# A change to a kernel

A Trainium2 kernel in raw Bass. Each change is traced through the code before it is run; then its result is given, and at the end why.

## The inputs

From the reference program:

~~~python
D_MODEL = 1024
BATCH = 1
SEQ = 256
DEPTH = 1
HEAD_DIM = 64
FOX_HEADS = 8
DIFF_HEADS = 4
FOX_WIDTH = FOX_HEADS * HEAD_DIM
DIFF_WIDTH = DIFF_HEADS * 2 * HEAD_DIM
MIX_WIDTH = FOX_WIDTH + DIFF_WIDTH
IN_WIDTH = 3 * FOX_WIDTH + FOX_HEADS + 3 * DIFF_WIDTH
D_FF = ((8 * D_MODEL // 3 + 255) // 256) * 256
BLOCK_Q = 128
EPS = 1e-6
PLE_DIM = 256
SGU_CHUNK = 128
SGU_GROUPS = 8
SGU_WIDTH = D_MODEL
SGU_GROUP_DIM = SGU_WIDTH // SGU_GROUPS
ATT_HEADS = 16
ATT_WIDTH = ATT_HEADS * HEAD_DIM
MOBA_BLOCK = 256
MOBA_TOPK = 3
Q_CHUNK = 64
REL_BUCKETS = 32
REL_MAX_DIST = 1024
D_FF_2 = 4 * D_MODEL
SPLITS = (SGU_WIDTH, SGU_WIDTH, ATT_WIDTH, ATT_WIDTH, ATT_WIDTH, D_MODEL, D_MODEL)
IN_COLS = sum(SPLITS)
_gather_blocks = jax.vmap(jax.vmap(lambda blocks, idx: blocks[idx]))
_drawn_inputs = setup_inputs
def setup_inputs(seed=0):
    out = dict(first_inputs(seed))
    for name, value in second_inputs(seed + 1).items():
        if name != "x":
            out[name + "_2"] = value
    return out
def setup_inputs(seed=0):
    import zlib
    import numpy as np
    out = dict(_drawn_inputs(seed))
    spreads = {}
    factors = {'ln1_g': 8.0,
     'ln2_g': 8.0,
     'b_f': 8.0,
     'fox_qk_g': 8.0,
     'diff_qk_g': 8.0,
     'diff_lam': 3.128,
     'diff_norm_g': 25.732,
     'ln_v_g_2': 41.912,
     'ln_v_b_2': 64.0,
     'norm_ple_g_2': 200.0,
     'norm_mix_g_2': 8.0,
     'b_sgu_spatial_2': 8.0,
     'rel_bias_2': 27.093,
     'norm_ffn_g_2': 8.0,
     'p_2': 8.0,
     'w_ple_gate_2': 8.0,
     'w_ple_proj_2': 8.0}
    for name, (base, spread) in spreads.items():
        noise = np.random.default_rng([zlib.crc32(name.encode()), seed]).standard_normal(out[name].shape)
        drawn = base * np.exp(spread * noise) if base else spread * noise
        out[name] = __import__('jax').numpy.asarray(drawn.astype(out[name].dtype))
    for name, factor in factors.items():
        out[name] = (out[name] * factor).astype(out[name].dtype)
    return out
~~~

## The kernel

This version passes the check below. Parts that the changes do not touch are left out, as marked.

~~~python
from contextlib import ExitStack
from math import exp as _exp
import numpy as np
import concourse.bass as bass
from concourse import mybir
F32 = mybir.dt.float32
F32R = mybir.dt.float32r
ALU = mybir.AluOpType
ACT = mybir.ActivationFunctionType
AX = mybir.AxisListType.X
P = 128
D = 1024
S = 256
TB = S // P
KC = D // P
HD = 64
FOX, DIFF, MOBA = 8, 4, 16
GATE = HD + FOX
W = 512
DFF = 2816
DFF2 = 4096
EPS = 1e-6
MASKED = -1e30
BUCKETS = 32
LAM_INIT = 0.8 - 0.6 * _exp(0.0)
SKEW = 384
RAW, SPL = 5, 3
STAGE = 19820
C_ID, C_MASK, C_ALIBI, C_HOT = 0, 128, 384, 1408
C_ALL = C_HOT + SKEW
V_LN1, V_B1, V_LN2, V_MIX, V_FFN, V_PLE, V_BS, V_QK, V_DN = 0, 8, 24, 32, 40, 48, 56, 64, 68
V_ALL = 69
V_EARLY = V_LN2
V_C = V_ALL + 3
PAIRS = FOX // 2 + DIFF + MOBA // 2
FOX_P, DIFF_P = FOX // 2, DIFF
BETWEEN = {"fox": (2, 1, 1, 2, 2), 1: (2, 1, 1, 2, 1), 2: (2, 1, 1, 1, 1), 3: (2, 0, 1, 1, 1),
           "diff": (2, 0, 1, 0, 1), 7: (1, 0, 1, 0, 1),
           "moba": (2, 0, 1, 0, 1), 8: (2, 0, 1, 0, 0), 15: (2, 1, 1, 0, 1)}
def kind_of(u):
    return "fox" if u < FOX_P else "diff" if u < FOX_P + DIFF_P else "moba"
def plan():
    tiles, slabs, order = [], [], []
    def tile(name, n, chunks, operand, width=W):
        tiles.append(dict(name=name, n=n, K=chunks, operand=operand, width=width))
        return len(tiles) - 1
    def slab(T, weight, col, k0, chunks=4, width=W):
        s = len(slabs)
        slabs.append(dict(weight=weight, row=k0 * P, chunks=chunks, col=col, cols=width))
        return [("piece", dict(T=T, k=k0 + j, slab=s, off=j * width, first=j == 0, last=j == chunks - 1))
                for j in range(chunks)]
    def whole(name, n, weight, col, operand, width=W):
        T = tile(name, n, KC, operand, width)
        return slab(T, weight, col, 0, 4, width) + slab(T, weight, col, 4, 4, width) + [("evac", T)]
    def long(name, n, weight, operand, chunks):
        T = tile(name, n, chunks, operand)
        out = []
        for k0 in range(0, chunks, 4):
            out += slab(T, weight, n * W, k0, min(4, chunks - k0))
        return out + [("evac", T)]
    def halves(name, weight, col, operand, ahead, between, after=()):
        Ts = [tile(name, n, KC, operand) for n in range(2)]
        out = slab(Ts[0], weight, col, 0) + ahead + slab(Ts[1], weight, col + W, 0) + between
        for n, T in enumerate(Ts):
            out += slab(T, weight, col + n * W, 4) + [("evac", T)] + (after[n] if after else [])
        return out
    def insert(items, *at):
        out = list(items)
        for pos, steps in sorted(at, reverse=True, key=lambda x: x[0]):
            out[pos:pos] = steps
        return out
    def attention(us, filler, late=()):
        filler = list(filler)
        def fill(n):
            out = []
            while n > 0 and filler:
                it = filler.pop(0)
                out.append(it)
                n -= it[0] in ("piece", "ada")
            while filler and filler[0][0] not in ("piece", "ada"):
                out.append(filler.pop(0))
            return out
# ... lines 83 to 105 left out
    def turns(kind, n, pairs):
        return [("turn", (kind, n, h)) for h in pairs]
    def parts(kind, n, pairs):
        return [("part", (kind, n, h)) for h in pairs]
    ada = [("ada", j) for j in range(3 * KC)]
    fox = [tile("fox", n, KC, "h") for n in range(2)]
    def column(j):
        return [("col", j), ("part0", j)]
    def rows(j):
        return [("chunk", j), ("rows", j)]
    early = [("split", None)]
# ... lines 117 to 123 left out
            order += {KC - 4: [("setup", 0)], KC - 3: early + [("relbias", 0)]}.get(j, [])
        elif j == KC - 2:
            order += [pair[0], *early, ("vectors", 0)]
            second = pair[1]
        else:
            order += [pair[0], ("evac", fox[0]), second, pair[1], ("evac", fox[1])]
    order += early + [("fgate", 0), ("unit", 0), ("logf", 0), ("unit", 1)]
    now = whole("fox", 2, "w_in", 2 * W, "h")
    order += insert(now, (4, early), (6, [("heads", 0)]))
    tail = []
    for n in range(3):
        tail += whole("diff", n, "w_in", 3 * W + FOX + n * W, "h")
    tail = insert(tail, (11, [("unit", 2)]), (20, [("unit", 3)]), (23, ada[8:10]))
    wo = [tile("w_out", n, KC, "mix") for n in range(2)]
# ... lines 138 to 149 left out
        width = min(W, DFF - n * W)
# ... lines 151 to 200 left out
            held = tiles[it[1]["T"]]["name"] == "w_out" and it[1]["k"] == 4 and tiles[it[1]["T"]]["n"] == 1
# ... lines 202 to 212 left out
TILES, SLABS, ORDER, TURNS = plan()
assert [p["slab"] for kind, p in ORDER if kind == "piece" and p["first"]] == list(range(len(SLABS)))
LAST_SLAB = {p["T"]: p["slab"] for kind, p in ORDER if kind == "piece"}
STREAM = [it for it in ORDER if it[0] in ("split", "ada", "chunk")]
STREAM_AT = {it: n for n, it in enumerate(STREAM)}
def transfers(it):
    return 2 if it[0] == "chunk" else 1
def spread(ap, n):
    return bass.AP(tensor=ap.tensor, offset=ap.offset, ap=[list(d) for d in ap.ap] + [[0, n]])
def backwards(ap):
    d = [list(x) for x in ap.ap]
    step, n = d[-1]
    return bass.AP(tensor=ap.tensor, offset=ap.offset + step * (n - 1), ap=d[:-1] + [[-step, n]])
def twice(ap):
    d = [list(d) for d in ap.ap]
    return bass.AP(tensor=ap.tensor, offset=ap.offset, ap=[d[0], [0, TB], d[1]])
def slabs_before(step, operand):
    n = 0
    for it in ORDER:
        if it == step:
            return n
        if it[0] == "piece" and it[1]["last"] and TILES[it[1]["T"]]["operand"] == operand:
            n = it[1]["slab"] + 1
    raise ValueError(step)
def turned_head(u, i):
    k = kind_of(u)
    if k == "fox":
        return 2 * u + i
    if k == "diff":
        return FOX + u - FOX_P
    return FOX + DIFF + 2 * (u - FOX_P - DIFF_P) + i
def pair_of_turned(j):
    if j < FOX:
        return j // 2
    if j < FOX + DIFF:
        return FOX_P + j - FOX
    return FOX_P + DIFF_P + (j - FOX - DIFF) // 2
def build(nc, A, out):
    ctx = ExitStack()
    with ctx:
        def sem(name):
            return ctx.enter_context(nc.semaphore(name))
        def sb(name, shape, dt=F32, where=None):
            return (where or ctx).enter_context(nc.sbuf_tensor(name, shape, dt))
        PS = ctx.enter_context(nc.psum_tensor("PS", [P, 8, W], F32))
        skew = nc.dram_tensor("skew_dram", [MOBA, SKEW], F32, kind="Internal")
        g_dram = nc.dram_tensor("g_dram", [2, D], F32, kind="Internal")
        whi = sb("whi", [P, SPL, 4 * W], F32R)
        wlo = sb("wlo", [P, SPL, 4 * W], F32R)
# ... lines 262 to 270 left out
        AB = sb("AB", [P, 4, KC], F32, g)
# ... lines 272 to 295 left out
        _ = sb("setup_space", [P, 1472], F32, gg)
# ... lines 297 to 299 left out
        _ = sb("relrow_space", [P, 1024], F32, gg)
# ... lines 301 to 335 left out
        pp = sb("pp", [P, TB, D], F32, g)
        gfin = sb("gfin", [P, D], F32, g)
        fin = sb("fin", [P, TB, D], F32, g)
        thp = sb("thp", [P, 2, TB, W], F32, g)
        g.close()
        _ = sb("stage_space", [P, STAGE])
# ... lines 342 to 353 left out
        expo = sb("expo", [P, 16])
# ... lines 355 to 358 left out
        nss = sb("nss", [P, 6, TB, 2])
        nrs = sb("nrs", [P, 6, TB])
        nrs2 = sb("nrs2", [P, 6, TB])
# ... lines 362 to 368 left out
        rows_done = sem("rows_done")
        ada_used = sem("ada_used")
        gemm_done = sem("gemm_done")
# ... lines 372 to 412 left out
        sums_made = sem("sums_made")
        norm_rs = sem("norm_rs")
# ... lines 415 to 458 left out
        x_done = sem("x_done")
# ... lines 460 to 464 left out
        ple_th = sem("ple_th")
# ... lines 466 to 484 left out
        p_ps = sem("p_ps")
        p_hi = sem("p_hi")
        p_lo = sem("p_lo")
        pp_in = sem("pp_in")
        gfin_in = sem("gfin_in")
        out_made = sem("out_made")
        out_done = sem("out_done")
        act_step = sem("act_step")
        dve_step = sem("dve_step")
        pool_step = sem("pool_step")
        def slab_view(t, slot, s):
            m = SLABS[s]
            return t[:, slot, 0:m["chunks"] * m["cols"]]
        def home(s):
            return (s // 2 % SPL, s % 2) if s < KC else ((s - KC // 2) % SPL, 0)
        def split_view(t, s):
            slot, half = home(s)
            return t[:, slot, half * 2 * W:half * 2 * W + SLABS[s]["chunks"] * SLABS[s]["cols"]]
        def slabs_under(s):
            slot, half = home(s)
            under = [e for e in range(s) if home(e)[0] == slot and (e >= KC or s >= KC or home(e)[1] == half)]
            return under[-1] + 1 if under else 0
        def landed(eng, it):
            n = STREAM_AT[it]
            eng.wait_ge(raw_in[n % RAW], 16 * sum(transfers(STREAM[m]) for m in range(n % RAW, n + 1, RAW)))
            return n % RAW
        def bank0(T):
            return 2 * (T % 2)
        def tile_ps(T):
            return PS[:, bank0(T):bank0(T) + TB, 0:TILES[T]["width"]]
        def complete(eng, T):
            if T == 0:
                eng.wait_ge(first_done, 1)
            else:
                eng.wait_ge(gemm_done, LAST_SLAB[T] + 1)
        def by_rows(T):
            return TILES[T]["name"] in ("w_out", "ple") and TILES[T]["n"] == 1
        def rows_complete(eng, T, t):
            if by_rows(T) and t == 0:
                eng.wait_ge(rows_done, 1 if TILES[T]["name"] == "w_out" else 2)
            else:
                complete(eng, T)
        def tile_readers(T):
            name, n = TILES[T]["name"], TILES[T]["n"]
            if name in ("fox", "diff"):
                j = n + (0 if name == "fox" else 3)
                return [(tok_in, j + 1)] + ([(sq_in, n + 1 + (0 if name == "fox" else 2))] if n < 2 else [])
            if name in ("q", "k", "vatt"):
                return [(tok2_in, 2 * ("q", "k", "vatt").index(name) + n + 1)]
            if name in ("w_out2", "ff2"):
                return [(x_done, 2 * ((4 if name == "w_out2" else 6) + n + 1))]
            if name in ("w_out", "down"):
                return [(scaled, 2 * ((0 if name == "w_out" else 2) + n + 1))]
            s, before = {"gate": (r_in, 0), "up": (hid_in, 0), "v": (v_in, 0), "u": (u_in, 0), "ga": (ga_th, 0),
                         "gb": (gb_in, 0), "ff1": (relu_in, 0), "ple_proj": (pp_in, 0), "ple": (ple_th, 0)}[name]
            return [(s, before + n + 1)]
        def turn_bank(q):
            return 4 + (q % 4 if q >= 2 else q % 2)
        def chunk_bank(j):
            return 6 + j % 2
        def row_of(j):
            return mod[:, 0, j % 2 * 256:(j % 2 + 1) * 256]
# ... lines 547 to 560 left out
        def is_affine(key):
            return key[0] == "norm" and key[1] == 1
        def affine(key):
            h = 2 * (key[2] % 2)
            return affb[:, h:h + 2, :]
        def gain_of(key, c):
            kind, n, h = key
            if kind == "norm" and n >= 2:
                v = (V_MIX, V_FFN, V_PLE)[n - 2] + 2 * h + c
                return col[:, v:v + 1]
            if kind == "diff":
                return col[:, V_ALL + 2:V_ALL + 3]
            return 0.5 if kind == "merge" else None
        def heads_of(u):
            k = kind_of(u)
            if k == "moba":
                c = (u - FOX_P - DIFF_P) * P
                return tok2[:, 0, :, c:c + P], tok2[:, 1, :, c:c + P], 0.125, 1.0, (tok2_in, 4)
            j = 0 if k == "fox" else 3
            c = (u if k == "fox" else u - FOX_P) * P
            gq, gk = (V_ALL, V_QK + 1) if k == "fox" else (V_ALL + 1, V_QK + 3)
            return (tok1[:, j, :, c:c + P], tok1[:, j + 1, :, c:c + P],
                    col[:, gq:gq + 1], col[:, gk:gk + 1], (qk_ready, 2 if k == "fox" else 4))
        def scores_sb(u):
            return (sc2 if kind_of(u) == "moba" else sc1)[:, u % 2]
        def probs_T(u):
            return pt2 if kind_of(u) == "moba" else pt1
        def heads_bank(u):
            return 7 if kind_of(u) == "moba" else 4
        def probs_bank(u, n):
            return (4, 6)[n] if kind_of(u) == "moba" else 6
        def squares_of(n, t, h):
            if n in (3, 4):
                return mod[:, t, :]
            return (None, xnb, xnb, None, None, fin)[n][:, t, h * W:(h + 1) * W]
        NSETUP = 6
        NROWS = 10
        QB = ((0, P), (P, 3 * P))
        block = ctx.enter_context(nc.Block())
        @block.sync
        def _(sp):
            for n, it in enumerate(STREAM):
                if it == ("chunk", 0):
                    sp.dma_start(x[:, :, :], A["x"][0].rearrange("(t p) d -> p t d", p=P)).then_inc(x_in, 16)
                elif it == ("split", 4):
                    for name, v in (("ln2_g", V_LN2), ("norm_mix_g_2", V_MIX), ("norm_ffn_g_2", V_FFN),
                                    ("norm_ple_g_2", V_PLE)):
                        sp.dma_start(vec[v:v + KC, :], A[name].rearrange("a (r q) -> (a r) q", q=P)).then_inc(vec_in, 16)
                    sp.dma_start(vec[V_BS:V_BS + KC, :], A["b_sgu_spatial_2"][0]).then_inc(vec_in, 16)
                elif it == ("split", 3):
                    for name, r in (("fox_qk_g", V_QK), ("diff_qk_g", V_QK + 2)):
                        for h in range(2):
                            sp.dma_start(vec[r:r + 2, h * HD:(h + 1) * HD], A[name][0]).then_inc(vec_in, 16)
                    sp.dma_start(vec[V_DN:V_DN + 1, :], A["diff_norm_g"]).then_inc(vec_in, 16)
                elif it == ("split", 2):
                    for r in (0, HD):
                        sp.dma_start(wfg[:, :, r:r + FOX], A["w_in"][0, :, 3 * W:3 * W + FOX].rearrange("(c p) h -> p c h", p=P)
                                     ).then_inc(gate_w_in, 16)
                if n >= RAW:
                    kind, i = STREAM[n - RAW]
                    if kind == "ada":
                        sp.wait_ge(ada_used, i - KC + 1)
                    elif kind == "chunk":
                        sp.wait_ge(rows_ps, i + 1)
                    else:
                        sp.wait_ge(lo_made, i + 1)
                if it[0] == "chunk":
                    dst = raw[:, n % RAW, :].rearrange("p (k a c) -> p k a c", k=KC, a=2)
                    for a in range(2):
                        c = a * D + it[1] * P
                        sp.dma_start(dst[:, :, a, :], A["w_ada"][0, :, c:c + P].rearrange("(k p) c -> p k c", p=P)
                                     ).then_inc(raw_in[n % RAW], 16)
                    continue
                if it[0] == "ada":
                    pack, k = divmod(it[1], KC)
                    w, dst = A["w_ada"], raw[:, n % RAW, :]
                    src = w[0, k * P:(k + 1) * P, pack * 4 * W:(pack + 1) * 4 * W]
                else:
                    m = SLABS[it[1]]
                    src = A[m["weight"]][0, m["row"]:m["row"] + m["chunks"] * P,
                                         m["col"]:m["col"] + m["cols"]].rearrange("(c p) n -> p c n", p=P)
                    dst = slab_view(raw, n % RAW, it[1]).rearrange("p (c n) -> p c n", c=m["chunks"])
                sp.dma_start(dst, src).then_inc(raw_in[n % RAW], 16)
            for n in range(2 * TB):
                t, h = divmod(n, 2)
                sp.wait_ge(out_made, n + 1)
                sp.dma_start(out[0, t * P:(t + 1) * P, h * W:(h + 1) * W], fin[:, t, h * W:(h + 1) * W]
                             ).then_inc(out_done, 16)
            sp.wait_ge(out_done, 16 * 2 * TB)
        @block.tensor
        def _(pe):
            reader = {}
            def take(*banks):
                for b in banks:
                    for s, v in reader.pop(b, ()):
                        pe.wait_ge(s, v)
            def products(out_ap, pairs):
                for n, (a, b) in enumerate(pairs):
                    last = pe.matmul(out_ap, a, b, start=(n == 0), stop=(n == len(pairs) - 1))
                return last
            def operand_ready(T, k):
                name = TILES[T]["operand"]
                if name == "mix":
                    if k < 4:
                        pe.wait_ge(mix_lo, k + 1)
                    else:
                        pe.wait_ge(turn_lo, TURNS[("diff", 0, (k - 4) // 2)] + 1)
                elif TILES[T]["name"] in ("fox", "diff"):
                    pe.wait_ge(part_lo, k + 1)
                elif name == "p":
                    pe.wait_ge(p_lo, 1)
                elif name == "hid":
                    kind = "hid" if TILES[T]["K"] == DFF // P else "hid2"
                    pe.wait_ge(turn_lo, TURNS[(kind, k // 4, k % 4 // 2)] + 1)
                else:
                    tn = TILES[T]["name"]
                    key = {"gate": ("norm", 1), "up": ("norm", 1),
                           "w_out2": ("merge",), "ff1": ("norm", 3), "ple": ("norm", 4)}.get(tn, ("norm", 2))
                    key = ("merge", k // 4, k % 4 // 2) if key == ("merge",) else (*key, k // 2)
                    pe.wait_ge(turn_lo, TURNS[key] + 1)
            def operand(T, k, t):
                name = TILES[T]["operand"]
                big = hidT1 if TILES[T]["K"] == DFF // P else hidT2
                src = {"h": hT, "mix": mixT, "p": pT, "hid": big}[name]
                return src[:, 0, k, t * P:(t + 1) * P], src[:, 1, k, t * P:(t + 1) * P]
            for it in ORDER:
                kind, i = it
                if kind == "piece":
# ... lines 689 to 691 left out
                        pe.wait_ge(hi_made, s + 1)
                        pe.wait_ge(lo_made, s + 1)
                    if k == 0 and T >= 2:
                        for ready in tile_readers(T - 2):
                            pe.wait_ge(*ready)
                    operand_ready(T, k)
                    def product(k, off, t):
                        wh = split_view(whi, s)[:, off:off + width]
                        wl = split_view(wlo, s)[:, off:off + width]
                        ah, al = operand(T, k, t)
                        o = PS[:, bank0(T) + t, 0:width]
                        end = k == TILES[T]["K"] - 1
                        pe.matmul(o, ah, wh, start=(k == 0), stop=False)
                        pe.matmul(o, ah, wl, start=False, stop=False)
                        return pe.matmul(o, al, wh, start=False, stop=end)
                    if s == LAST_SLAB[T] and by_rows(T):
                        if not i["first"]:
                            continue
                        for k2 in range(k + 1, k + 4):
                            operand_ready(T, k2)
                        for t in range(TB):
                            for j in range(4):
                                last = product(k + j, off + j * width, t)
                            if t == 0:
                                last.then_inc(rows_done, 1)
                        last.then_inc(gemm_done, 1)
                        continue
                    for t in range(TB):
                        last = product(k, off, t)
                    if i["last"]:
                        last.then_inc(gemm_done, 1)
                    elif (T, k) == (0, KC - 1):
                        last.then_inc(first_done, 1)
                elif kind == "cond":
                    pe.wait_ge(cond_in, 32)
# ... lines 727 to 940 left out
        def _(act):
# ... lines 942 to 945 left out
            act.dma_start(vec[V_B1:V_B1 + 2 * KC, :], A["b_ada"][:, 0:2 * D].rearrange("a (r q) -> (a r) q", q=P)
                          ).then_inc(early_in, 16)
            def squares(n, h):
                if n == 1:
                    act.wait_ge(rel_out, 16)
                if n in (3, 4):
                    act.wait_ge(sums_made, 4 * (n - 1) + 2 * h)
                for t in range(TB):
                    act.wait_ge(x_done, 2 * (2 * n - 2 + h) + t + 1)
                    act.activation(squares_of(n, t, h), x[:, t, h * W:(h + 1) * W], ACT.Square,
                                   accum_out=nss[:, n, t, h:h + 1]).then_inc(sums_made, 1)
            for it in ORDER:
                kind, i = it
                if kind == "split":
                    slot = landed(act, it)
                    if slabs_under(i):
                        act.wait_ge(gemm_done, slabs_under(i))
                    act.activation(split_view(whi, i), slab_view(raw, slot, i), ACT.Copy).then_inc(hi_made, 1)
                elif kind == "sums0":
                    act.wait_ge(x_in, 16)
                    act.activation(xn1[:, 0, :], x[:, 0, :], ACT.Square, accum_out=nss[:, 0, 0, 0:1]).then_inc(sums0_made, 1)
                elif kind == "rows":
                    act.wait_ge(rows_ps, i + 1)
                    if i >= 2:
                        act.wait_ge(col_ps, i - 1)
                    act.activation(row_of(i), PS[:, 4 + i % 2, 0:256], ACT.Copy).then_inc(row_in, 1)
                elif kind == "part0":
                    act.wait_ge(aff_made, i + 1)
                    act.activation(hT[:, 0, i, :], aff1[:, i % 2, :], ACT.Copy).then_inc(part_hi, 1)
                elif kind == "cond":
                    act.wait_ge(c_col, 1)
                    act.activation(cond[:, 0, :], col[:, V_C:V_C + KC], ACT.Tanh, scale=0.5).then_inc(cond_th, 1)
                elif kind == "setup":
                    act.wait_ge(zeroed, 1)
                    act.wait_ge(gate_w_in, 32)
                    act.activation(wfgs[:, 0], wfg[:, :, :], ACT.Copy).then_inc(wfg_hi, 1)
                elif kind == "lam":
                    act.wait_ge(lam_dot, 1)
                    act.activation(lam[:, 2:4], lam[:, 0:2], ACT.Exp).then_inc(lam_exp, 1)
                elif kind == "sums" and i != (5, 0):
                    squares(*i)
                elif kind == "norm" and i == 0:
                    act.wait_ge(norm_rs, 1)
                    act.activation(xn1[:, 0, :], x[:, 0, :], ACT.Copy, scale=nrs[:, 0, 0:1]).then_inc(xn_act, 1)
                elif kind == "part" or kind == "turn" and not is_affine(i):
                    q = TURNS[i]
                    _, _, dst, c0 = turn_of(i)
                    b = turn_bank(q)
                    hi = dst[:, 0, c0:c0 + 2, :]
                    if dst is hT and slabs_before(it, "h"):
                        act.wait_ge(gemm_done, slabs_before(it, "h"))
                    if kind == "part":
                        act.wait_ge(turn_aff, q_affine(i) + 1)
                        act.activation(hi, affine(i), ACT.Copy).then_inc(turn_hi, 1)
                    else:
                        act.wait_ge(turned, q + 1)
# ... lines 1002 to 1071 left out
                elif kind == "pT":
                    act.wait_ge(p_ps, 1)
                    act.activation(pT[:, 0].rearrange("p c s -> p (c s)"), PS[:, 4, :], ACT.Copy).then_inc(p_hi, 1)
                elif kind == "evac":
                    T = i
                    name, n, width = TILES[T]["name"], TILES[T]["n"], TILES[T]["width"]
                    ps, cols = tile_ps(T), slice(n * W, (n + 1) * W)
                    rs, half_rs = nrs, nrs2
                    def rows(out, func, factor, n):
                        act.wait_ge(norm_rs, n)
                        for t in range(TB):
                            last = act.activation(out[:, t, :], PS[:, bank0(T) + t, :], func, scale=factor[:, n, t:t + 1])
                        return last
                    if name in ("fox", "diff", "v", "u", "q", "k", "vatt", "ga", "gb", "gate", "ff1", "ple_proj"):
                        complete(act, T)
                    if name in ("fox", "diff"):
                        j = n + (0 if name == "fox" else 3)
                        act.activation(tok1[:, j], ps, ACT.Copy).then_inc(tok_in, 1)
                        if n < 2:
                            m = n + (0 if name == "fox" else 2)
                            if m:
                                act.wait_ge(hss_in, m)
                            act.activation(sq[:, :, :], ps, ACT.Square).then_inc(sq_in, 1)
                    elif name == "v":
                        rows(vb[:, :, cols], ACT.Gelu_apprx_tanh, rs, 2).then_inc(v_in, 1)
                    elif name == "u":
                        rows(ub[:, :, cols], ACT.Gelu_apprx_tanh, rs, 2).then_inc(u_in, 1)
# ... lines 1099 to 1108 left out
                    elif name == "gb":
                        act.wait_ge(sgu_ps, 2)
                        rows(vb[:, :, cols], ACT.Tanh, half_rs, 2).then_inc(gb_in, 1)
                    elif name == "gate":
                        if n:
                            act.wait_ge(r_in, n)
                        act.activation(th1[:, :, 0:width], ps, ACT.Tanh, scale=0.5).then_inc(gate_th, 1)
                    elif name == "ff1":
                        if n >= 2:
                            act.wait_ge(turned, TURNS[("hid2", n - 2, 1)] + 1)
                        act.activation(hid2[:, n % 2], ps, ACT.Relu).then_inc(relu_in, 1)
                    elif name == "ple_proj":
                        act.activation(pp[:, :, cols], ps, ACT.Copy).then_inc(pp_in, 1)
                    elif name == "ple":
                        act.wait_ge(norm_rs, 4)
                        for t in range(TB):
                            rows_complete(act, T, t)
                            act.activation(thp[:, n, t, :], PS[:, bank0(T) + t, :], ACT.Tanh,
                                           scale=half_rs[:, 4, t:t + 1]).then_inc(ple_th, 1)
                            if (n, t) == (1, 0):
                                squares(5, 0)
        @block.vector
        def _(dve):
            own = [0]
            def then(ins):
                ins.then_inc(dve_step, 1)
                own[0] += 1
                dve.wait_ge(dve_step, own[0])
            def whole(t):
                return t.bitcast(F32)
            dve.memset(table[BUCKETS:BUCKETS + 1, :], MASKED).then_inc(table_set, 1)
            for it in ORDER:
                kind, i = it
                if kind == "split":
                    slot = landed(dve, it)
                    dve.wait_ge(hi_made, i + 1)
                    if slabs_under(i):
                        dve.wait_ge(gemm_done, slabs_under(i))
                    dve.tensor_tensor(split_view(wlo, i), slab_view(raw, slot, i),
                                      whole(split_view(whi, i)), ALU.subtract).then_inc(lo_made, 1)
# ... lines 1149 to 1218 left out
                    def columns(b, j0):
                        return PS[:, b, :].rearrange("p (c j r) -> p j c r", c=4, j=4)[:, j0:j0 + 2, :, 0]
# ... lines 1221 to 1227 left out
                elif kind == "norm" and i == 0:
                    dve.wait_ge(norm_rs, 1)
                    dve.tensor_scalar(xn1[:, 1, :], x[:, 1, :], nrs[:, 0, 1:2], None, ALU.mult).then_inc(xn_dve, 1)
                elif kind == "norm" and i == 1:
                    for t in range(TB):
                        dve.wait_ge(rs1_made, t + 1)
                        dve.tensor_scalar(diag[:, t, :], ident, nrs[:, 1, t:t + 1], None, ALU.mult).then_inc(diag_made, 1)
                elif kind == "final":
                    dve.wait_ge(gfin_in, 16)
                    for t in range(TB):
                        dve.wait_ge(norm_rs, 5 + t)
                        for h in range(2):
                            cols = slice(h * W, (h + 1) * W)
                            dve.scalar_tensor_tensor(out=fin[:, t, cols], in0=x[:, t, cols], scalar=nrs[:, 5, t:t + 1],
                                                     in1=gfin[:, cols], op0=ALU.mult, op1=ALU.mult
                                                     ).then_inc(out_made, 1)
                elif kind == "turn" and is_affine(i):
                    q, b, c0 = TURNS[i], turn_bank(TURNS[i]), 2 * i[2]
                    dve.wait_ge(turned, q + 1)
                    dve.wait_ge(ab_made, 1)
                    if i[2] >= 2:
                        dve.wait_ge(turn_lo, q - 1)
# ... lines 1250 to 1422 left out
                elif kind == "evac":
                    T = i
# ... lines 1425 to 1471 left out
                    elif name == "ff1":
                        dve.wait_ge(relu_in, n + 1)
                        h = hid2[:, n % 2]
                        dve.tensor_tensor(h, h, h, ALU.mult).then_inc(hid2_in, 1)
                    elif name == "ple":
                        dve.wait_ge(pp_in, 2)
                        for t in range(TB):
                            dve.wait_ge(ple_th, 2 * n + t + 1)
                            then(dve.scalar_tensor_tensor(out=thp[:, n, t, :], in0=thp[:, n, t, :], scalar=1.0,
                                                          in1=pp[:, t, cols], op0=ALU.add, op1=ALU.mult))
                            dve.scalar_tensor_tensor(out=x[:, t, cols], in0=thp[:, n, t, :], scalar=0.5,
                                                     in1=x[:, t, cols], op0=ALU.mult, op1=ALU.add).then_inc(x_done, 1)
        @block.gpsimd
        def _(pool):
            own = [0]
            def then(ins):
                ins.then_inc(pool_step, 1)
                own[0] += 1
                pool.wait_ge(pool_step, own[0])
            def inverse_root(dst, sums, width):
                then(pool.tensor_scalar(dst, sums, 1.0 / width, EPS, ALU.mult, ALU.add))
                n = dst.shape[-1]
                return pool.tensor_tensor(dst, dst, expo[:, 0:n], ALU.pow)
# ... lines 1495 to 1500 left out
            for it in ORDER:
# ... lines 1502 to 1506 left out
                        pool.dma_start(mod[32 * j:32 * j + 32, 1:3, :],
                                       bass.AP(tensor=bias.tensor, offset=bias.offset + (4 + j) * W,
                                               ap=[[0, 32], [4 * W, 2], [1, W]])).then_inc(late_bias_in, 16)
                    pool.dma_start(alibi[:, :, :], A["constants"][:, C_ALIBI:C_HOT].rearrange("p (h k) -> p h k", h=DIFF)
                                   ).then_inc(alibi_in, 16)
                elif kind == "final":
                    for t in range(TB):
                        c = slice(t, t + 1)
                        pool.wait_ge(sums_made, 4 * 4 + 2 + t + 1)
                        then(pool.tensor_tensor(nss[:, 5, c, 0], nss[:, 5, c, 0], nss[:, 5, c, 1], ALU.add))
                        inverse_root(nrs[:, 5, c], nss[:, 5, c, 0], D).then_inc(norm_rs, 1)
                elif kind == "norm":
                    n = i
                    if n == 1:
                        for t in range(TB):
                            pool.wait_ge(sums_made, 3 + t)
                            then(pool.tensor_tensor(nss[:, 1, t:t + 1, 0], nss[:, 1, t:t + 1, 0], nss[:, 1, t:t + 1, 1], ALU.add))
                            last = inverse_root(nrs[:, 1, t:t + 1], nss[:, 1, t:t + 1, 0], D)
                            last.then_inc(rs1_made, 1)
                        continue
                    if n:
                        pool.wait_ge(sums_made, 4 * n)
                        then(pool.tensor_tensor(nss[:, n, :, 0], nss[:, n, :, 0], nss[:, n, :, 1], ALU.add))
                    else:
# ... lines 1531 to 1547 left out
                    elif n == 2:
                        pool.wait_ge(gemm_done, slabs_before(("norm", 2), "hid"))
                        pool.wait_ge(x_done, 8)
                        pool.dma_start(ws[:, :, :], A["w_sgu_spatial_2"][0].rearrange("g t s -> t g s")
                                       ).then_inc(ws_in, 16)
# ... lines 1553 to 1555 left out
                        pool.wait_ge(score_ps, 2 * PAIRS)
                        pool.dma_start(pin[:, :, :], A["p_2"][0, 0].rearrange("(t p) f -> p t f", p=P)).then_inc(p_in, 16)
                    elif n == 4:
                        pool.wait_ge(gemm_done, slabs_before(("norm", 4), "hid"))
                        pool.dma_start(gfin[:, :], A["norm_final_g_2"].rearrange("(a d) -> a d", a=1).to_broadcast([P, D])
                                       ).then_inc(gfin_in, 16)
                elif kind == "unit":
                    pool.wait_ge(hss_in, i + 1)
                    inverse_root(hrs[:, i, :], hss[:, i, :], HD).then_inc(hrs_made, 1)
                elif kind == "grow":
                    pool.wait_ge(mod_in, 1 + i)
                    pool.dma_start(g_dram.ap()[i].rearrange("(j w) -> j w", j=2), mod[64 * i:64 * i + 64:32, 1 + i, :]
                                   ).then_inc(g_out, 16)
# ... lines 1569 to 1571 left out
                    else:
                        pool.wait_ge(gemm_done, slabs_before(it, "hid"))
                    pool.dma_start((g1row, g2row[:, :])[i], g_dram.ap()[i:i + 1, :].to_broadcast([P, D])
                                   ).then_inc((g1_row, g2_row)[i], 16)
                elif kind == "diffnorm":
                    c = slice(2 * TB * i, 2 * TB * (i + 1))
                    pool.wait_ge(dsq_in, 2 * i + 2)
                    inverse_root(drs[:, c], dss[:, c], 2 * HD).then_inc(drs_made, 1)
                elif kind == "spatial":
                    pool.wait_ge(ws_in, 16)
# ... lines 1582 to 1596 left out
def q_affine(key):
    return key[2]
# ... lines 1599 to 1614 left out
_INS = ["x", "c", "ln1_g", "ln2_g", "w_ada", "b_ada", "w_in", "b_f", "fox_qk_g", "diff_qk_g", "diff_lam",
# ... lines 1616 to 1618 left out
def kernel(**inputs):
# ... lines 1620 to 1623 left out
    for name in _INS + ["constants"]:
        a = constants() if name == "constants" else np.ascontiguousarray(inputs[name])
        arrays[f"in_{name}"] = a
        args[name] = nc.dram_tensor(f"in_{name}", a.shape, mybir.dt.from_np(a.dtype), kind="ExternalInput").ap()
    result = nc.dram_tensor("out_x", (1, S, D), F32, kind="ExternalOutput").ap()
# ... lines 1629 to 1632 left out
~~~

## The check

Each version is built for the chip and then run in the instruction-level simulator with its race detector on. The run must end, and the outputs must be finite and agree with the reference within bounds. A version can fail by a data race, a semaphore race, a deadlock, NaN or inf, wrong values, a read of memory that it has not written, or a refusal by the build. The simulator fills memory that was never written with NaN and refuses most reads of bytes that still belong to an earlier tile.

## Change 1, to the kernel above

~~~diff
--- before.py
+++ after.py
@@ -127,7 +127,7 @@
             second = pair[1]
         else:
             order += [pair[0], ("evac", fox[0]), second, pair[1], ("evac", fox[1])]
-    order += early + [("fgate", 0), ("unit", 0), ("logf", 0), ("unit", 1)]
+    order += early + [("fgate", 0), ("unit", 0), ("unit", 1), ("logf", 0)]
     now = whole("fox", 2, "w_in", 2 * W, "h")
     order += insert(now, (4, early), (6, [("heads", 0)]))
     tail = []
@@ -488,6 +488,8 @@
         pp_in = sem("pp_in")
         gfin_in = sem("gfin_in")
         out_made = sem("out_made")
+        out_act = sem("out_act")
+        gain_in = sem("gain_in")
         out_done = sem("out_done")
         act_step = sem("act_step")
         dve_step = sem("dve_step")
@@ -519,9 +521,14 @@
                 eng.wait_ge(gemm_done, LAST_SLAB[T] + 1)
         def by_rows(T):
             return TILES[T]["name"] in ("w_out", "ple") and TILES[T]["n"] == 1
+        def row_parts(T, t):
+            name, n, width = (TILES[T][v] for v in ("name", "n", "width"))
+            if (name, n, t) == ("ple", 1, 1):
+                return [(bank0(T) + 1, 0, W // 2), (turn_bank(TURNS[("norm", 4, 0)]), W // 2, W)]
+            return [(bank0(T) + t, 0, width)]
         def rows_complete(eng, T, t):
-            if by_rows(T) and t == 0:
-                eng.wait_ge(rows_done, 1 if TILES[T]["name"] == "w_out" else 2)
+            if by_rows(T) and (t == 0 or len(row_parts(T, t)) > 1):
+                eng.wait_ge(rows_done, 1 if TILES[T]["name"] == "w_out" else 2 + t)
             else:
                 complete(eng, T)
         def tile_readers(T):
@@ -643,7 +650,7 @@
                 sp.dma_start(dst, src).then_inc(raw_in[n % RAW], 16)
             for n in range(2 * TB):
                 t, h = divmod(n, 2)
-                sp.wait_ge(out_made, n + 1)
+                sp.wait_ge((out_act, out_made)[h], t + 1)
                 sp.dma_start(out[0, t * P:(t + 1) * P, h * W:(h + 1) * W], fin[:, t, h * W:(h + 1) * W]
                              ).then_inc(out_done, 16)
             sp.wait_ge(out_done, 16 * 2 * TB)
@@ -695,11 +702,12 @@
                         for ready in tile_readers(T - 2):
                             pe.wait_ge(*ready)
                     operand_ready(T, k)
-                    def product(k, off, t):
-                        wh = split_view(whi, s)[:, off:off + width]
-                        wl = split_view(wlo, s)[:, off:off + width]
+                    def product(k, off, t, part):
+                        b, c0, c1 = part
+                        wh = split_view(whi, s)[:, off + c0:off + c1]
+                        wl = split_view(wlo, s)[:, off + c0:off + c1]
                         ah, al = operand(T, k, t)
-                        o = PS[:, bank0(T) + t, 0:width]
+                        o = PS[:, b, 0:c1 - c0]
                         end = k == TILES[T]["K"] - 1
                         pe.matmul(o, ah, wh, start=(k == 0), stop=False)
                         pe.matmul(o, ah, wl, start=False, stop=False)
@@ -710,14 +718,18 @@
                         for k2 in range(k + 1, k + 4):
                             operand_ready(T, k2)
                         for t in range(TB):
-                            for j in range(4):
-                                last = product(k + j, off + j * width, t)
-                            if t == 0:
-                                last.then_inc(rows_done, 1)
+                            for part in row_parts(T, t):
+                                for j in range(4):
+                                    last = product(k + j, off + j * width, t, part)
+                                if (t, part[2]) != (TB - 1, W):
+                                    last.then_inc(rows_done, 1)
                         last.then_inc(gemm_done, 1)
                         continue
+                    if k == 0 and row_parts(T, 1)[-1][0] > 3:
+                        take(row_parts(T, 1)[-1][0])
                     for t in range(TB):
-                        last = product(k, off, t)
+                        for part in row_parts(T, t):
+                            last = product(k, off, t, part)
                     if i["last"]:
                         last.then_inc(gemm_done, 1)
                     elif (T, k) == (0, KC - 1):
@@ -954,6 +966,11 @@
                     act.wait_ge(x_done, 2 * (2 * n - 2 + h) + t + 1)
                     act.activation(squares_of(n, t, h), x[:, t, h * W:(h + 1) * W], ACT.Square,
                                    accum_out=nss[:, n, t, h:h + 1]).then_inc(sums_made, 1)
+            half_rs = nrs2
+            def last_squares(m, t, h, c0, c1):
+                act.wait_ge(x_done, 16 + m)
+                act.activation(thp[:, h, t, c0:c1], x[:, t, h * W + c0:h * W + c1], ACT.Square, scale=1.0 / 32,
+                               accum_out=nss[:, 0, 0, 0:1] if c0 else nss[:, 5, t, h:h + 1]).then_inc(sums_made, 1)
             for it in ORDER:
                 kind, i = it
                 if kind == "split":
@@ -982,8 +999,22 @@
                 elif kind == "lam":
                     act.wait_ge(lam_dot, 1)
                     act.activation(lam[:, 2:4], lam[:, 0:2], ACT.Exp).then_inc(lam_exp, 1)
-                elif kind == "sums" and i != (5, 0):
+                elif kind == "sums" and i[0] != 5:
                     squares(*i)
+                elif kind == "final":
+                    last_squares(3, 0, 1, 0, W)
+                    act.wait_ge(ple_th, 4)
+                    act.wait_ge(gemm_done, len(SLABS))
+                    part = row_parts(len(TILES) - 1, 1)[1]
+                    act.activation(thp[:, 1, 1, W // 2:W], PS[:, part[0], 0:W // 2], ACT.Tanh,
+                                   scale=half_rs[:, 4, 1:2]).then_inc(ple_th, 1)
+                    last_squares(4, 1, 1, 0, W // 2)
+                    last_squares(5, 1, 1, W // 2, W)
+                    for t in range(TB):
+                        act.wait_ge(norm_rs, 5 + t)
+                        act.wait_ge(gain_in, t + 1)
+                        act.activation(fin[:, t, 0:W], fin[:, t, 0:W], ACT.Copy, scale=nrs[:, 5, t:t + 1]
+                                       ).then_inc(out_act, 1)
                 elif kind == "norm" and i == 0:
                     act.wait_ge(norm_rs, 1)
                     act.activation(xn1[:, 0, :], x[:, 0, :], ACT.Copy, scale=nrs[:, 0, 0:1]).then_inc(xn_act, 1)
@@ -1076,7 +1107,7 @@
                     T = i
                     name, n, width = TILES[T]["name"], TILES[T]["n"], TILES[T]["width"]
                     ps, cols = tile_ps(T), slice(n * W, (n + 1) * W)
-                    rs, half_rs = nrs, nrs2
+                    rs = nrs
                     def rows(out, func, factor, n):
                         act.wait_ge(norm_rs, n)
                         for t in range(TB):
@@ -1123,10 +1154,12 @@
                         act.wait_ge(norm_rs, 4)
                         for t in range(TB):
                             rows_complete(act, T, t)
-                            act.activation(thp[:, n, t, :], PS[:, bank0(T) + t, :], ACT.Tanh,
+                            b, c0, c1 = row_parts(T, t)[0]
+                            act.activation(thp[:, n, t, c0:c1], PS[:, b, 0:c1 - c0], ACT.Tanh,
                                            scale=half_rs[:, 4, t:t + 1]).then_inc(ple_th, 1)
                             if (n, t) == (1, 0):
-                                squares(5, 0)
+                                last_squares(1, 0, 0, 0, W)
+                                last_squares(2, 1, 0, 0, W)
         @block.vector
         def _(dve):
             own = [0]
@@ -1233,14 +1266,15 @@
                         dve.wait_ge(rs1_made, t + 1)
                         dve.tensor_scalar(diag[:, t, :], ident, nrs[:, 1, t:t + 1], None, ALU.mult).then_inc(diag_made, 1)
                 elif kind == "final":
-                    dve.wait_ge(gfin_in, 16)
-                    for t in range(TB):
-                        dve.wait_ge(norm_rs, 5 + t)
-                        for h in range(2):
-                            cols = slice(h * W, (h + 1) * W)
-                            dve.scalar_tensor_tensor(out=fin[:, t, cols], in0=x[:, t, cols], scalar=nrs[:, 5, t:t + 1],
-                                                     in1=gfin[:, cols], op0=ALU.mult, op1=ALU.mult
-                                                     ).then_inc(out_made, 1)
+                    right = slice(W, D)
+                    dve.wait_ge(x_done, 16 + 5)
+                    then(dve.tensor_tensor(fin[:, 1, right], x[:, 1, right], gfin[:, right], ALU.mult))
+                    dve.wait_ge(norm_rs, 5)
+                    dve.scalar_tensor_tensor(out=fin[:, 0, right], in0=x[:, 0, right], scalar=nrs[:, 5, 0:1],
+                                             in1=gfin[:, right], op0=ALU.mult, op1=ALU.mult).then_inc(out_made, 1)
+                    dve.wait_ge(norm_rs, 5 + 1)
+                    dve.tensor_scalar(fin[:, 1, right], fin[:, 1, right], nrs[:, 5, 1:2], None, ALU.mult
+                                      ).then_inc(out_made, 1)
                 elif kind == "turn" and is_affine(i):
                     q, b, c0 = TURNS[i], turn_bank(TURNS[i]), 2 * i[2]
                     dve.wait_ge(turned, q + 1)
@@ -1475,12 +1509,15 @@
                         dve.tensor_tensor(h, h, h, ALU.mult).then_inc(hid2_in, 1)
                     elif name == "ple":
                         dve.wait_ge(pp_in, 2)
-                        for t in range(TB):
-                            dve.wait_ge(ple_th, 2 * n + t + 1)
-                            then(dve.scalar_tensor_tensor(out=thp[:, n, t, :], in0=thp[:, n, t, :], scalar=1.0,
-                                                          in1=pp[:, t, cols], op0=ALU.add, op1=ALU.mult))
-                            dve.scalar_tensor_tensor(out=x[:, t, cols], in0=thp[:, n, t, :], scalar=0.5,
-                                                     in1=x[:, t, cols], op0=ALU.mult, op1=ALU.add).then_inc(x_done, 1)
+                        parts = [(t, c0, c1) for t in range(TB) for _, c0, c1 in row_parts(T, t)]
+                        for m, (t, c0, c1) in enumerate(parts):
+                            c = slice(n * W + c0, n * W + c1)
+                            th = thp[:, n, t, c0:c1]
+                            dve.wait_ge(ple_th, 2 * n + m + 1)
+                            then(dve.scalar_tensor_tensor(out=th, in0=th, scalar=1.0, in1=pp[:, t, c],
+                                                          op0=ALU.add, op1=ALU.mult))
+                            dve.scalar_tensor_tensor(out=x[:, t, c], in0=th, scalar=0.5, in1=x[:, t, c],
+                                                     op0=ALU.mult, op1=ALU.add).then_inc(x_done, 1)
         @block.gpsimd
         def _(pool):
             own = [0]
@@ -1510,11 +1547,17 @@
                     pool.dma_start(alibi[:, :, :], A["constants"][:, C_ALIBI:C_HOT].rearrange("p (h k) -> p h k", h=DIFF)
                                    ).then_inc(alibi_in, 16)
                 elif kind == "final":
-                    for t in range(TB):
-                        c = slice(t, t + 1)
-                        pool.wait_ge(sums_made, 4 * 4 + 2 + t + 1)
-                        then(pool.tensor_tensor(nss[:, 5, c, 0], nss[:, 5, c, 0], nss[:, 5, c, 1], ALU.add))
-                        inverse_root(nrs[:, 5, c], nss[:, 5, c, 0], D).then_inc(norm_rs, 1)
+                    first = nss[:, 5, :, 0]
+                    pool.wait_ge(sums_made, 4 * 4 + 2)
+                    then(pool.tensor_scalar(first, first, EPS, None, ALU.add))
+                    pool.wait_ge(sums_made, 4 * 4 + 3)
+                    then(pool.tensor_tensor(first[:, 0:1], first[:, 0:1], nss[:, 5, 0, 1:2], ALU.add))
+                    pool.tensor_tensor(nrs[:, 5, 0:1], first[:, 0:1], expo[:, 0:1], ALU.pow).then_inc(norm_rs, 1)
+                    pool.wait_ge(sums_made, 4 * 4 + 4)
+                    then(pool.tensor_tensor(first[:, 1:2], first[:, 1:2], nss[:, 5, 1, 1:2], ALU.add))
+                    pool.wait_ge(sums_made, 4 * 4 + 5)
+                    then(pool.tensor_tensor(first[:, 1:2], first[:, 1:2], nss[:, 0, 0, 0:1], ALU.add))
+                    pool.tensor_tensor(nrs[:, 5, 1:2], first[:, 1:2], expo[:, 0:1], ALU.pow).then_inc(norm_rs, 1)
                 elif kind == "norm":
                     n = i
                     if n == 1:
@@ -1559,6 +1602,11 @@
                         pool.wait_ge(gemm_done, slabs_before(("norm", 4), "hid"))
                         pool.dma_start(gfin[:, :], A["norm_final_g_2"].rearrange("(a d) -> a d", a=1).to_broadcast([P, D])
                                        ).then_inc(gfin_in, 16)
+                elif kind == "sums" and i == (5, 0):
+                    pool.wait_ge(gfin_in, 16)
+                    for t in range(TB):
+                        pool.wait_ge(x_done, 16 + t + 1)
+                        pool.tensor_tensor(fin[:, t, 0:W], x[:, t, 0:W], gfin[:, 0:W], ALU.mult).then_inc(gain_in, 1)
                 elif kind == "unit":
                     pool.wait_ge(hss_in, i + 1)
                     inverse_root(hrs[:, i, :], hss[:, i, :], HD).then_inc(hrs_made, 1)
~~~

### Trace

1. Hunks, in order.
- `order +=`: `("unit", 1)` now precedes `("logf", 0)`.
- Two new semaphores, `out_act` and `gain_in`.
- `row_parts` and `rows_complete`: row block 1 of the second `ple` tile splits into columns 0:256 in bank `bank0(T) + 1` and 256:512 in `turn_bank(TURNS[("norm", 4, 0)])`.
- SP: output DMAs wait on `out_act` (h=0) or `out_made` (h=1).
- PE: `product` takes a part, `rows_done` gains one increment, and `take` is called on the borrowed bank.
- ACT: `last_squares`, a new `final` arm, `half_rs` hoisted, `ple` evacuation of part 0, and junk squares into `thp` instead of `fin`.
- DVE: new `final` using `x`, `gfin`, `fin`, `nrs`; `ple` evacuation runs over parts.
- Pool: new `final` over `nss`, `nrs`; new `("sums", (5, 0))` arm writing `fin[:, t, 0:W]`.

2. Order swap. The Pool line is `pool.wait_ge(hss_in, i + 1)` with `inverse_root(hrs[:, i, :] ...)`. Unit 1 still follows unit 0, so counts on `hss_in` and `hrs_made` keep their order. The `logf` arms are left out; no printed line ties them to unit 1.

3. `rows_done` by hand. `w_out` n=1: t=0 part ends at 512, (0,512) differs from (1,512), value 1; t=1 gives no increment. `ple` n=1: t=0 gives 2; t=1, c1=256 gives 3; t=1, c1=512 raises `gemm_done` instead. Waits: `w_out` t=0 wants 1, `ple` t=0 wants 2, `ple` t=1 wants 2+1=3. All match. Matmuls complete in program order according to the Trainium skill's TensorE page, so each last increment covers its part.

4. Does the split damage accumulation? Each part sits alone in its bank, 256 fp32 wide, and begins with `start=(k == 0)`. The PSUM page says such a start clears bits over the whole 2 KiB bank; with one group per bank nothing is lost. Weight columns are `off + c0:off + c1` = 256:512 for part 1, and the output is 0:256 of the borrowed bank. Correct.

5. Is the borrowed bank free? `take` waits on the registered readers, and `operand_ready` at k=0 waits `turn_lo` for that same turn. The other three turns of norm 4 use q+1..q+3, hence other banks. The `pT` arm uses bank 4, but its place in ORDER and the PE lines that fill `reader` are left out; no fault can be shown there. The read `row_parts(len(TILES) - 1, 1)[1]` needs the last tile to be `ple` n=1; its creation line is also left out.

6. `ple_th` and `x_done`. ACT n=0: `ple_th` 1, 2. n=1: 3 (row 0), 4 (row 1 left), then 5 in `final`. DVE waits `2 * n + m + 1`: 1, 2, then 3, 4, 5. `x_done` becomes 17, 18, 19, 20, 21. `last_squares` waits on 17, 18 for the left halves, 19 for row 0 right, 20 and 21 for the two quarters of row 1 right. Deadlock? ACT's `final` first needs `x_done` 19, which needs only `ple_th` 3; then it issues 5, which frees DVE's last trip. No cycle.

7. Junk output of the squares goes to `thp[:, h, t, c0:c1]`. DVE's last read of each such range is the instruction that increments `x_done`, and ACT waits on that value. Ordered. The bytes of `fin` written by Pool come after `x_done` 17, which implies the `ple` n=0 products finished and `pp_in` reached 2.

8. Sums. Scale 1/32 squared is 1/1024, so the sums are means, and EPS is added once by Pool. `sums_made` stands at 16 after norms 1 to 4, then 17 to 21. Pool waits 18, 19, 20, 21 and consumes `nss[5,:,0]`, `nss[5,0,1]`, `nss[5,1,1]`, `nss[0,0,0]`. The writes match: `accum_out` goes to `nss[:, 0, 0, 0:1]` only for c0=256. Each dependent Pool pair is separated by `then`. The values are right.

9. Readers of `gfin`. The write is Pool's `pool.dma_start(gfin[:, :], ...).then_inc(gfin_in, 16)` in norm 4. The old DVE `final` began with `dve.wait_ge(gfin_in, 16)`; that line is deleted. What orders the new first read?
~~~python
dve.wait_ge(x_done, 16 + 5)
then(dve.tensor_tensor(fin[:, 1, right], x[:, 1, right], gfin[:, right], ALU.mult))
~~~
`x_done` 21 is DVE's own increment. It follows `ple_th` 5 from ACT.

10. Could `ple_th` 5 carry the DMA's completion? ACT before it waits on `x_done` 17 to 19, `rows_done`, `gemm_done`, `norm_rs` 4 and its own `ple_th` 4. `norm_rs` 4 comes from Pool, which issued the DMA; issuing is not landing, and the DMA page says that only the full semaphore increment shows the data has landed. The new wait `pool.wait_ge(gfin_in, 16)` stands in the `("sums", (5, 0))` arm. Its consequences are `gain_in` and later `norm_rs` 5 and 6. ACT waits on `gain_in` only after the last squares, thus after `ple_th` 5. DVE waits on `norm_rs` 5 only after the row 1 multiplication. No printed edge reaches that first read.

11. Could the unseen DVE arms wait on `gfin_in`? They are partly left out; every printed use is the Pool wait and the deleted DVE wait. The second DVE read, row 0 right, is covered: it follows `norm_rs` 5, which Pool raises after its own `gfin_in` wait. So only `gfin[:, W:D]` in the first multiplication is exposed. Physically the DMA probably lands long before, so values would look right; the missing edge is the fault.

12. Tail of the outputs. `fin[:, 1, right]` is written under `then`, then scaled after `norm_rs` 6. `fin[:, t, 0:W]` by Pool reaches ACT through `gain_in` t+1 and SP through `out_act` t+1. `out_made` reaches 1 for row 0 and 2 for row 1. All four DMAs are ordered. Pool's multiplication reads SBUF only, so it is legal.

13. Weighing. Counts, arithmetic, banks and deadlock close on the printed lines. The one open edge is the DMA write of `gfin` against DVE's first read in `final`, unordered on every schedule since its wait was removed and no other chain replaces it. The race detector is expected to report that pair. The remaining doubt is an unseen wait on `gfin_in` in the left-out DVE or ACT lines.

Verdict before the run: it fails with a data race (chance of passing: 12 in 100).

### Result

The version failed with a data race.

~~~text
RaceCondition: Single-core race (core 0)
READ(gfin) without proper synchronization with prior op WRITE(gfin) that updates gfin_in to 16, but this READ only waited on gfin_in >= 0. The prior op is SDMA packets on SWDGE queue 0 (qPoolDynamic) engines 0,1,2,3,4,5,6,7,8,9,10,11,12,13,14,15 (#21 on engine 0).
Prior Instruction I-7948 :  PL DMACopy wait:S[gemm_done]>=120 out=[dt.float32@gfin_set:[[1024, 128], [1, 1024]]] in=[dt.float32@in_norm_final_g_2_set:[[0, 128], [1, 1024]]] queue=qPoolDynamic mode=Copy oob_is_err=True cce_op=AluOpType.bypass single_packet=False ant_dge_precooked=False  update:S[gfin_in]+=16
Current Instruction I-7819 : DVE TensorTensor wait:S[x_done]>=21 out=[dt.float32@fin_set+1536:[[2048, 128], [1, 512]]] in=[dt.float32@x_set+1536:[[2048, 128], [1, 512]], dt.float32@gfin_set+512:[[1024, 128], [1, 512]]] op=AluOpType.mult  update:S[dve_step]++1
~~~

## Trying a fix

Steps 9 to 11 of the trace found this. DVE I-7819 waits only for `x_done` 21 and reads `gfin` from element 512, while Pool's DMA I-7948 raises `gfin_in` by 16, of which DVE has waited for 0. The repair puts `gfin_in` 16 on DVE before that read.

~~~diff
--- before.py
+++ after.py
@@ -1268,4 +1268,5 @@
                 elif kind == "final":
                     right = slice(W, D)
+                    dve.wait_ge(gfin_in, 16)
                     dve.wait_ge(x_done, 16 + 5)
                     then(dve.tensor_tensor(fin[:, 1, right], x[:, 1, right], gfin[:, right], ALU.mult))
~~~

The restored wait orders both DVE reads of `gfin` after the full increment of the DMA, and no later increment of `gfin_in` is printed. Pool issues that DMA in norm 4, whose waits need nothing from DVE's `final`, so no cycle arises. The risk left is a second fault that the first hid: the borrowed bank, the readers registered for `take`, or the junk writes into `thp`. Trace steps 5 to 8 and 12 speak against most of these. Chance of passing: 82 in 100.

The patched version passed the check.

The run confirms that the restored wait removes the race and that no second fault stops this version in the simulator; the patched version was not run on a chip. It cures the fault and keeps the rest of the change, though no hunk was tested alone. Pool's own read of `gfin` already has its wait.

## Why change 1 failed

The deciding rule is on the Trainium skill's DMA page: only the full semaphore increment shows that the data has landed. Before the change, the `dve.wait_ge(gfin_in, 16)` that opened DVE's `final` stood ahead of every read of `gfin` in that arm. A chip has the same hole: a late DMA would give DVE stale gain bytes, though how often is not run.

The trace in hindsight. The verdict before the run was right, and by the real cause. Steps 9 and 10 decided it, and both hold: one noticed the deleted wait, the other found no edge through `ple_th`, `norm_rs` or `gain_in` to the first read.

Step 5 took the four norm 4 turns to have consecutive numbers, and left the bank 4 reader and the last tile open; those lines are left out. Step 2 left the `logf` arms open. Step 11 feared an unseen wait on `gfin_in`; the message settles that none on DVE stands ahead of that read. Its remark that the DMA probably lands long before is a guess, not run. The pass of the patched version, which keeps the split bank, the sums and the reordered units, settles the other doubts for the simulator only.

To carry over. When a rewritten block moves a read of a DMA-loaded buffer earlier or drops its opening wait, list the waits removed and follow each semaphore that now stands before the first read back to the DMA's completion. A wait added on another engine helps only if its signal reaches the reader before that read.
